# A change to a kernel

A Trainium2 kernel in Tile. Each change is traced through the code before it is run; then its result is given, and at the end why.

## The inputs

From the reference program:

~~~python
D_MODEL = 1024
BATCH = 1
SEQ = 512
DEPTH = 1
NSA_HEADS = 8
NSA_KV_HEADS = 2
NSA_GROUP = NSA_HEADS // NSA_KV_HEADS
NSA_HEAD_DIM = 128
CMP_BLOCK = 32
CMP_STRIDE = 16
CMP_HIDDEN = 256
SEL_BLOCK = 64
SEL_TOPK = 16
WINDOW = 512
NSA_Q_BLOCK = 64
MLA_HEADS = 8
MLA_Q_RANK = 384
MLA_KV_RANK = 256
MLA_NOPE_DIM = 128
MLA_ROPE_DIM = 64
MLA_QK_DIM = MLA_NOPE_DIM + MLA_ROPE_DIM
MLA_V_DIM = 128
MLA_Q_BLOCK = 128
D_FF = 2816
CONV_WIDTH = 3
ROPE_THETA = 10000.0
NORM_EPS = 1e-6
NEG_INF = -1e30
SEL_FORCE = 1e9
W_NSA_Q = NSA_HEADS * NSA_HEAD_DIM
W_NSA_KV = NSA_KV_HEADS * NSA_HEAD_DIM
IN_SPLITS = (W_NSA_Q,
             W_NSA_KV, W_NSA_KV,
             W_NSA_KV, W_NSA_KV,
             W_NSA_KV, W_NSA_KV,
             3 * NSA_HEADS,
             MLA_Q_RANK, MLA_KV_RANK,
             MLA_ROPE_DIM,
             2 * D_MODEL)
IN_WIDTH = sum(IN_SPLITS)
IN_OFFSETS = tuple(int(v) for v in np.cumsum(IN_SPLITS)[:-1])
~~~

The reference program's inputs, by name, type and shape:

~~~text
x: float32 [1, 512, 1024]
c: float32 [1, 1024]
w_ada: float32 [1, 1024, 6144]
b_ada: float32 [1, 6144]
attn_norm: float32 [1, 1024]
ffn_norm: float32 [1, 1024]
w_in: float32 [1, 1024, 5336]
nsa_q_norm: float32 [1, 128]
nsa_kc_norm: float32 [1, 128]
nsa_ks_norm: float32 [1, 128]
nsa_kw_norm: float32 [1, 128]
cmp_k_pe: float32 [1, 32, 128]
cmp_k_w1: float32 [1, 4096, 256]
cmp_k_w2: float32 [1, 256, 128]
cmp_v_pe: float32 [1, 32, 128]
cmp_v_w1: float32 [1, 4096, 256]
cmp_v_w2: float32 [1, 256, 128]
mla_cq_norm: float32 [1, 384]
mla_ckv_norm: float32 [1, 256]
w_uq: float32 [1, 384, 1536]
w_ukv: float32 [1, 256, 2048]
mla_q_norm: float32 [1, 192]
mla_k_norm: float32 [1, 192]
w_o: float32 [1, 1024, 1024]
w_up: float32 [1, 1024, 5632]
w_conv: float32 [1, 3, 5632]
b_conv: float32 [1, 5632]
w_down: float32 [1, 2816, 1024]
~~~

## The kernel

This version passes the check below. Parts that the changes do not touch are left out, as marked.

~~~python
from contextlib import ExitStack
import numpy as np
import concourse.bass as bass
import concourse.tile as tile
from concourse import mybir
from concourse._compat import with_exitstack
from concourse.masks import make_identity
F32 = mybir.dt.float32
F32R = mybir.dt.float32r
BF16 = mybir.dt.bfloat16
AF = mybir.ActivationFunctionType
ALU = mybir.AluOpType
AX = mybir.AxisListType
P = 128
S = 512
D = 1024
NT = S // P
KD = D // P
HD = 128
EPS = 1e-6
NEG = -1e30
BIG_F = 3e38
DFF = 2816
NF = DFF // P
O_Q, O_KC, O_VC, O_KS, O_VS, O_KW, O_VW = 0, 1024, 1280, 1536, 1792, 2048, 2304
O_NG, O_CQ, O_CKV, O_KR, O_BG = 2560, 2584, 2968, 3224, 3288
QK = 192
TABW = 1665
RD = 64
LATE = (0, 1, 1, 1, 2, 2, 2, 3, 3, 4, 5, 6, 7, 8, 9, 9, 9)
X_ACT = ((0, 0, 1, 1), (1, 1, 1, 1))
# ... lines 32 to 38 left out
):
    nc = tc.nc
    vec, act, pool, pe = nc.vector, nc.scalar, nc.gpsimd, nc.tensor
    dma = nc.sync.dma_start
    dma2 = nc.gpsimd.dma_start
    const = ctx.enter_context(tc.tile_pool(name="const", bufs=1))
    big = ctx.enter_context(tc.tile_pool(name="big", bufs=1))
    wp = ctx.enter_context(tc.tile_pool(name="wp", bufs=1))
    pj = ctx.enter_context(tc.tile_pool(name="pj", bufs=1))
    sm = ctx.enter_context(tc.tile_pool(name="sm", bufs=4))
    ps = ctx.enter_context(tc.tile_pool(name="ps", bufs=2, space=bass.MemoryType.PSUM))
    W_PRIO = [-50]
    def priority(offset):
        def deco(fn):
            def run(*a, **k):
                with tc.high_priority(offset=offset()):
                    return fn(*a, **k)
            return run
        return deco
    BANKS = {"S": 2, "T": 2, "O": 1, "G": 2, "F": 1}
    def bank(tag):
        return ps.tile([P, 512], F32, name="ps" + tag, tag=tag, bufs=BANKS[tag])
    BIG = {"hT": 16, "U": 8, "KV": 6, "KS": 2, "cq": 10, "q": 4, "ml": 12}
    def slot(tag, name, dtype=F32):
        n = 544 if tag == "KS" else 512
        return big.tile([P, n], dtype, name=name, tag=tag, bufs=BIG[tag])
    def f(ap):
        return ap.bitcast(F32)
    def split(hi, lo, src):
        act.activation(hi, src, AF.Copy)
        vec.tensor_sub(lo, src, f(hi))
    def mm(o, lhsT, rhs, start, stop, pin=False):
        ins = pe.matmul(o, lhsT, rhs, start=start, stop=stop, skip_group_check=True)
        if pin:
            tc.keep_in_program_order(ins)
    def mm3(o, ah, al, bh, bl, start, stop, pin=False):
        mm(o, ah, bh, start, False, pin)
        mm(o, ah, bl, False, False, pin)
        mm(o, al, bh, False, stop, pin)
    def raw_unit():
        return wp.tile([P, 512], F32, name="wr", tag="wr", bufs=5)
    @priority(lambda: W_PRIO[0])
    def load_w(segs, k0, kk, raw=None, tag=None):
        n = sum(g[2] for g in segs)
        assert kk * n <= 512
        raw = raw_unit() if raw is None else raw
        if tag:
            wh, wl = slot(tag, "wh", F32R), slot(tag, "wl", F32R)
        else:
            wh = wp.tile([P, 512], F32R, name="wh", tag="wh", bufs=4)
            wl = wp.tile([P, 512], F32R, name="wl", tag="wl", bufs=4)
        rv, hv, lv = (a[:, :kk * n].rearrange("p (k n) -> p k n", k=kk) for a in (raw, wh, wl))
        at = 0
        for src, c0, m in segs:
            dma(rv[:, :, at:at + m],
                src[k0 * P:(k0 + kk) * P, c0:c0 + m].rearrange("(k p) n -> p k n", p=P))
            at += m
        split(wh[:, :kk * n], wl[:, :kk * n], raw[:, :kk * n])
        return hv, lv
    def gemv_step(acc, w, k, init):
        if k == 0 and init:
            vec.tensor_scalar(acc, w, csil[:, 0:1], None, op0=ALU.mult)
        else:
            vec.scalar_tensor_tensor(acc, w, csil[:, k:k + 1], acc, op0=ALU.mult, op1=ALU.add)
    def gemv(acc, c0, init, ks=range(KD)):
        for k in ks:
            w = raw_unit()
            dma(w, w_ada[k * P:(k + 1) * P, c0:c0 + 512])
            gemv_step(acc, w, k, init)
    def rstd(o, ss, n, shape):
        ms = sm.tile(list(shape), F32, name="ms", tag="ms")
        vec.tensor_scalar(ms, ss, 1.0 / n, EPS, op0=ALU.mult, op1=ALU.add)
        nh = neghalf[:shape[0]]
        nh = nh.to_broadcast(list(shape)) if len(shape) == 2 else nh.unsqueeze(2).to_broadcast(list(shape))
        pool.tensor_tensor(o, ms, nh, op=ALU.pow)
    ident = const.tile([P, P], F32, name="ident")
    make_identity(nc, ident)
    neghalf = const.tile([P, 1], F32, name="neghalf")
    vec.memset(neghalf, -0.5)
    one = pj.tile([P, 512], F32, name="one", tag="t1")[:, 0:P]
    vec.memset(one, 1.0)
    onesr = const.tile([P, P], F32R, name="onesr")
    vec.tensor_copy(onesr, one)
    ones = f(onesr)
    fold = const.tile([P, 64], F32, name="fold")
# ... lines 124 to 127 left out
    colA = const.tile([P, 64], F32, name="colA")
    colB = const.tile([P, 76], F32, name="colB")
    gcol = const.tile([P, 1], F32, name="gcol")
    qcol = const.tile([P, 1], F32, name="qcol")
    csil = const.tile([P, KD], F32, name="csil")
    cw = const.tile([P, 4, 2 * NF], F32, name="cw")
    pe_t = colB[:, 12:76]
    mA = const.tile([P, KD], F32, name="mA")
    mS = const.tile([P, KD], F32, name="mS")
    fA = const.tile([P, KD], F32, name="fA")
    fS = const.tile([P, KD], F32, name="fS")
    maskr = const.tile([P, 512], BF16, name="maskr")
    tabs = const.tile([P, TABW], F32, name="tabs")
    CT, ST = tabs[:, 0:512], tabs[:, 512:1024]
    mC = tabs[:, 1024:1280].rearrange("p (t d) -> p t d", t=NT)
    mSn = tabs[:, 1280:1536].rearrange("p (t d) -> p t d", t=NT)
    maskc = tabs[:, 1536:1664].rearrange("p (t n) -> p t n", t=NT)
    rowc = tabs[:, 1664:1665]
    rowg = const.tile([P, 384], F32, name="rowg")
    g_mk, g_mq = rowg[:, 0:RD], rowg[:, RD:2 * RD]
    g_k = rowg[:, P:3 * P].rearrange("p (a d) -> p a d", a=2)
    gates = const.tile([P, 24, NT], F32, name="gates")
    krr = const.tile([P, NT, RD], F32, name="krr")
    krp = const.tile([P, NT, 2, RD], F32, name="krp")
    sskr = const.tile([P, NT], F32, name="sskr")
    kch = const.tile([P, 64], F32R, name="kch")
    kcl = const.tile([P, 64], F32R, name="kcl")
    vc3 = const.tile([96, 2, HD], F32R, name="vc3")
    hTh, hTl = [], []
    cqT, ckvT = [], []
    def gemm256(segs, post, tag="G", side=None, per=0):
        lh, ll = hTh, hTl
        bs = [bank(tag), bank(tag)]
        for u in range(4):
            wh, wl = load_w(segs, 2 * u, 2)
            for kk in range(2):
                k = 2 * u + kk
                for t in range(NT):
                    ts = slice(t * P, (t + 1) * P)
                    mm3(bs[t // 2][:, (t % 2) * 256:(t % 2 + 1) * 256], lh[k][:, ts], ll[k][:, ts],
                        wh[:, kk, :], wl[:, kk, :], t % 2 == 0 and k == 0, k == KD - 1)
            for _ in range(per):
                next(side, None)
        for th in range(2):
            post(th, bs[th])
    def rope_2x2(b, th, gain, m, name, C_t, S_t):
        qg = pj.tile([P, 512], F32, name=name, tag="qg")
        vec.tensor_mul(qg.rearrange("p (t e) -> p t e", t=m), b.rearrange("p (t e) -> p t e", t=m), gain)
        a1 = pj.tile([P, 512], F32, name="a1", tag="t1")
        a2 = pj.tile([P, 512], F32, name="a2", tag="t2")
# ... lines 178 to 181 left out
        vec.tensor_tensor(
            a2.rearrange("p (t h x d) -> p t h x d", t=2, h=2, x=2),
            bass.AP(tensor=qg.tensor, offset=qg.offset + 64,
                    ap=[qg.ap[0], [256, 2], [128, 2], [-64, 2], [1, 64]]),
            bass.AP(tensor=sv.tensor, offset=sv.offset, ap=[sv.ap[0], [HD, 2], [0, 2], [64, 2], [1, 64]]),
            op=ALU.mult)
        vec.tensor_add(a1, a1, a2)
        return a1
    def sumsq(b, dst):
        n = b.shape[-1]
        sq = pj.tile([P, QK], F32, name="sq", tag="sqs")
        act.activation(sq[:, 0:n], b, AF.Square, accum_out=dst)
    KV = {}
    def kv_group(g, s1=None, s2=None, tag="G"):
        Kt = {}
        for br in range(2):
            tg = ("KS", "KV")[br]
            Kt[br] = (slot(tg, f"Kh{br}", F32R), slot(tg, f"Kl{br}", F32R))
        if g:
            act.activation(Kt[0][0][:, 0:32], f(kch[:, 32:64]), AF.Copy)
            act.activation(Kt[0][1][:, 0:32], f(kcl[:, 32:64]), AF.Copy)
        KV[g] = (Kt, [])
        tabl = []
        def post_k(th, b):
            if not tabl:
                for src in (rope_c, rope_s):
                    tt_ = raw_unit().rearrange("p (t d) -> p t d", t=NT)
                    dma(tt_, src)
                    tabl.append(tt_)
            s4 = sm.tile([P, 4], F32, name="s4")
            for i in range(4):
                sumsq(b[:, i * HD:(i + 1) * HD], s4[:, i:i + 1])
            r4 = sm.tile([P, 4], F32, name="r4")
# ... lines 215 to 217 left out
            kn = pj.tile([P, 512], F32, name="kn", tag="qg")
            vec.tensor_mul(kn.rearrange("p (a d) -> p a d", a=4), a.rearrange("p (a d) -> p a d", a=4),
                           r4.unsqueeze(2).to_broadcast([P, 4, HD]))
            tr = bank("F")
            for br in range(2):
                for tt in range(2):
                    pe.transpose(tr[:, (br * 2 + tt) * P:(br * 2 + tt + 1) * P],
                                 kn[:, (tt * 2 + br) * P:(tt * 2 + br + 1) * P], ident)
            for br in range(2):
                cs = slice(th * 256 + 32 * (1 - br), (th + 1) * 256 + 32 * (1 - br))
                split(Kt[br][0][:, cs], Kt[br][1][:, cs], tr[:, br * 256:(br + 1) * 256])
        gemm256([(w_in, O_KS + g * P, P), (w_in, O_KW + g * P, P)], post_k, tag, s1, 4 if s1 else 0)
        V = KV[g][1]
        def post_v(th, b):
            vh, vl = slot("KV", f"Vh{th}", F32R), slot("KV", f"Vl{th}", F32R)
            split(vh, vl, b)
            V.append((vh, vl))
        gemm256([(w_in, O_VS + g * P, P), (w_in, O_VW + g * P, P)], post_v, "G", s2, 4 if s2 else 0)
    NQ = {}
    def q_head(h):
# ... lines 238 to 243 left out
        qg = pj.tile([P, 512], F32, name="qgT", tag="qg")
        act.activation(qg, b, AF.Copy, scale=qcol)
        sq = pj.tile([P, 512], F32, name="sqT", tag="t1")
# ... lines 247 to 250 left out
        rq = sm.tile([P, NT], F32, name="rq", tag="rq")
        rstd(rq, sb[:, 0:NT], HD, [P, NT])
        a2 = pj.tile([P, 512], F32, name="a2", tag="t2")
        vec.tensor_mul(a2[0:64, :], qg[64:128, :], ST[64:128, :])
        vec.tensor_mul(a2[64:128, :], qg[0:64, :], ST[0:64, :])
        a1 = pj.tile([P, 512], F32, name="a1", tag="t1")
        vec.tensor_mul(a1, qg, CT)
        vec.tensor_add(a1, a1, a2)
        qh, ql = slot("q", "qh", F32R), slot("q", "ql", F32R)
        split(qh, ql, a1)
        nrq = sm.tile([P, NT], F32, name="nrq", tag="nrq")
        vec.tensor_scalar(nrq, rq, -1.0, None, op0=ALU.mult)
        NQ[h] = (qh, ql, rq, nrq)
    MQ = {}
    def mla_q_pair(p):
# ... lines 266 to 268 left out
        ss = sm.tile([P, 2, NT], F32, name="ssm", tag="ssm")
        rq = sm.tile([P, 2, NT], F32, name="rm", tag="rm")
        sl = [load_w([(w_uq, p * 384, 384)], k, 1) for k in range(3)]
        for th in range(2):
            qn = pj.tile([P, 2, 2, HD], F32, name="qn", tag="qn")
            qr = pj.tile([P, 2, 2, RD], F32, name="qr", tag="qr")
            for tt in range(2):
# ... lines 276 to 278 left out
                for k in range(3):
                    wh, wl = sl[k]
                    mm3(b[:, 0:384], cqT[k][0][:, ts], cqT[k][1][:, ts], wh[:, 0, :], wl[:, 0, :],
                        k == 0, k == 2)
                bv = b[:, 0:384].rearrange("p (h e) -> p h e", h=2)
                for h in range(2):
                    sumsq(bv[:, h, :], ss[:, h, t:t + 1])
                act.activation(qn[:, tt], bv[:, :, 0:HD], AF.Copy)
                vec.tensor_mul(qr[:, tt], bv[:, :, HD:QK], g_mq[:, None, :].to_broadcast([P, 2, RD]))
            a12 = pj.tile([P, 512], F32, name="a12", tag="t1")
            a1, a2 = a12[:, 0:256], a12[:, 256:512]
            cv = mC[:, 2 * th:2 * th + 2, :].unsqueeze(2).to_broadcast([P, 2, 2, RD])
            vec.tensor_tensor(a1.rearrange("p (t h d) -> p t h d", t=2, h=2), qr, cv, op=ALU.mult)
            sv = mSn[:, 2 * th:2 * th + 2, :]
            vec.tensor_tensor(
                a2.rearrange("p (t h x d) -> p t h x d", t=2, h=2, x=2),
                bass.AP(tensor=qr.tensor, offset=qr.offset + 32,
                        ap=[qr.ap[0], [128, 2], [64, 2], [-32, 2], [1, 32]]),
                bass.AP(tensor=sv.tensor, offset=sv.offset, ap=[sv.ap[0], [RD, 2], [0, 2], [32, 2], [1, 32]]),
                op=ALU.mult)
            a3 = pj.tile([P, 512], F32, name="a3", tag="t2")
            vec.tensor_tensor(a3.rearrange("p (a u d) -> p a u d", a=4, u=2),
                              a1.rearrange("p (a d) -> p a d", a=4).unsqueeze(2).to_broadcast([P, 4, 2, RD]),
                              a2.rearrange("p (a d) -> p a d", a=4).unsqueeze(2).to_broadcast([P, 4, 2, RD]), op=ALU.add)
            cs = slice(th * 256, (th + 1) * 256)
            tr = bank("F")
            for h in range(2):
                for tt in range(2):
                    pe.transpose(tr[:, (h * 2 + tt) * P:(h * 2 + tt + 1) * P], qn[:, tt, h, :], ident)
            for h in range(2):
                tv = tr[:, h * 256:(h + 1) * 256]
                act.activation(qnh[h][:, cs], tv, AF.Copy, scale=gcol)
                vec.scalar_tensor_tensor(qnl[h][:, cs], tv, gcol, f(qnh[h][:, cs]), op0=ALU.mult, op1=ALU.subtract)
            tr = bank("F")
            for h in range(2):
# ... lines 314 to 316 left out
            act.activation(qst[th], tr, AF.Copy)
            vec.tensor_sub(qst[th][RD:P], tr[RD:P], f(qst[th][RD:P]))
        rstd(rq.rearrange("p h t -> p (h t)"), ss.rearrange("p h t -> p (h t)"), QK, [P, 8])
        nrq = sm.tile([P, 2, NT], F32, name="nrm", tag="nrm")
        vec.tensor_scalar(nrq, rq, -1.0, None, op0=ALU.mult)
        MQ[p] = (qnh, qnl, qst, nrq)
    MK = {}
    def mla_kv(h):
        knh, knl = slot("ml", "knh", F32R), slot("ml", "knl", F32R)
        krh, krl = slot("ml", "krh", F32R), slot("ml", "krl", F32R)
        vh, vl = slot("ml", "vh", F32R), slot("ml", "vl", F32R)
        wh, wl = load_w([(w_ukv, h * 256, 256)], 0, 2)
        kraw = pj.tile([P, NT, HD], F32, name="kraw", tag="qn")
        ss = sm.tile([P, NT], F32, name="ssk", tag="ssk")
        for th in range(2):
            b = bank("G")
            for tt in range(2):
                t = 2 * th + tt
                ts = slice(t * P, (t + 1) * P)
                for k in range(2):
                    mm3(b[:, tt * 256:(tt + 1) * 256], ckvT[k][0][:, ts], ckvT[k][1][:, ts], wh[:, k, :], wl[:, k, :],
                        tt == 0 and k == 0, k == 1)
            bv = b.rearrange("p (t e) -> p t e", t=2)
            t2 = slice(2 * th, 2 * th + 2)
            for tt in range(2):
                sumsq(bv[:, tt, 0:HD], ss[:, 2 * th + tt:2 * th + tt + 1])
            act.activation(kraw[:, t2, :], bv[:, :, 0:HD], AF.Copy)
            v2 = slice(th * 256, (th + 1) * 256)
            split(vh[:, v2].rearrange("p (t d) -> p t d", t=2), vl[:, v2].rearrange("p (t d) -> p t d", t=2),
                  bv[:, :, HD:256])
        tot = sm.tile([P, NT], F32, name="tot", tag="tot")
        vec.tensor_add(tot, ss, sskr)
        rk = sm.tile([P, NT], F32, name="rk", tag="rk")
        rstd(rk, tot, QK, [P, NT])
        vec.tensor_mul(kraw, kraw, rk.unsqueeze(2).to_broadcast([P, NT, HD]))
        vec.tensor_tensor(krp, krr.unsqueeze(2).to_broadcast([P, NT, 2, RD]),
                          rk.unsqueeze(2).unsqueeze(3).to_broadcast([P, NT, 2, RD]), op=ALU.mult)
        tr = bank("F")
        for t in range(NT):
            pe.transpose(tr[:, t * P:(t + 1) * P], kraw[:, t, :], ident)
        split(knh, knl, tr)
        tr = bank("F")
        for t in range(NT):
            pe.transpose(tr[:, t * P:(t + 1) * P], krp[:, t].rearrange("p a d -> p (a d)"), ident)
        act.activation(krh, tr, AF.Copy)
        vec.tensor_sub(krl[0:RD], tr[0:RD], f(krh[0:RD]))
        MK[h] = (knh, knl, krh, krl, vh, vl)
    with tc.tile_pool(name="p1", bufs=1) as p1:
        x8 = [p1.tile([P, 4, 512], F32, name=f"x{t}", tag="x8", bufs=2) for t in range(2)]
        xt = [[x8[t // 2][:, (t % 2) * 2 + i, :] for i in range(2)] for t in range(NT)]
        qs = [slot("q", f"qs{i}") for i in range(4)]
        rowsA = p1.tile([64, P], F32, name="rowsA")
        dma(rowsA, vec_a)
# ... lines 370 to 375 left out
        cth = sm.tile([P, KD], F32, name="cth")
# ... lines 377 to 379 left out
        ssh = sm.tile([P, NT, 2], F32, name="ssh")
        ssx = sm.tile([P, NT], F32, name="ssx")
        rsx = sm.tile([P, NT], F32, name="rsx")
        for t in range(NT):
            for i in range(2):
                if i:
                    scr = pj.tile([P, 512], F32, name="scr", tag="t2")
                    vec.tensor_tensor_reduce(scr, xt[t][i], xt[t][i], 1.0, 0.0, ALU.mult, ALU.add, ssh[:, t, i:i + 1])
                else:
                    scr = pj.tile([P, 512], F32, name="scr", tag="qg")
# ... lines 390 to 395 left out
        def x_half(i):
            for t in range(NT):
                if X_ACT[i][t]:
                    act.activation(xt[t][i], xt[t][i], AF.Copy, scale=rsx[:, t:t + 1])
                else:
                    vec.tensor_scalar(xt[t][i], xt[t][i], rsx[:, t:t + 1], None, op0=ALU.mult)
            for k in range(4 * i, 4 * i + 4):
                tr = bank("T")
                for t in range(NT):
                    pe.transpose(tr[:, t * P:(t + 1) * P], xt[t][i][:, (k % 4) * P:(k % 4 + 1) * P], ident)
                xk = slot("KV", f"xnT{k}") if k < 6 else slot("KS", f"xnT{k}")[:, 0:512]
                act.activation(xk, tr, AF.Copy)
                xnT.append(xk)
        x_half(0)
        ACC = {}
        def mod_acc(j):
            if j % 2 == 0:
                acc = slot("U", "acc")
                for k in range(KD):
                    a = slot("ml", "ada")
                    dma(a.rearrange("p (s n) -> p s n", s=2),
                        w_ada[k * P:(k + 1) * P, 0:2 * D].rearrange("p (s n) -> p s n", s=2)[:, :, j * P:(j + 2) * P])
                    gemv_step(acc, a, k, True)
                for i in range(2):
                    ACC[j + i] = [acc[:, s * 256 + i * P:s * 256 + (i + 1) * P] for s in range(2)]
        def mod_cols(j):
            b = bank("T")
            for s in range(2):
                mm(b[:, s:s + 1], ACC[j][s], ones[:, 0:1], True, True)
            vec.tensor_add(mS[:, j:j + 1], b[:, 0:1], colA[:, 16 + j:17 + j])
            bp = sm.tile([P, 1], F32, name="bp")
            vec.scalar_tensor_tensor(bp, b[:, 1:2], 1.0, colA[:, 24 + j:25 + j], op0=ALU.add, op1=ALU.add)
            vec.tensor_mul(mA[:, j:j + 1], bp, colA[:, 8 + j:9 + j])
        rowsB = p1.tile([76, P], F32, name="rowsB")
# ... lines 430 to 437 left out
        def late_load(i):
            for dst, src in late[LATE[i]:LATE[i + 1]]:
                tc.keep_in_program_order(dma(dst, src))
# ... lines 441 to 443 left out
        def prep(k):
            mod_acc(k)
            mod_cols(k)
            wk[k] = (load_w([(w_in, O_NG, 408)], k, 1, slot("cq", "wr1")),
                     load_w([(w_in, O_KC, 384)], k, 1, slot("cq", "wr2")))
            late_load(k)
            h = pj.tile([P, 512], F32, name="h", tag="t1")
            act.activation(h, xnT[k], AF.Identity, scale=mA[:, k:k + 1], bias=mS[:, k:k + 1])
            hh, hl = slot("hT", f"hTh{k}", F32R), slot("hT", f"hTl{k}", F32R)
            split(hh, hl, h)
            hTh.append(hh)
            hTl.append(hl)
# ... lines 456 to 476 left out
        gt = p1.tile([P, NT, 24], F32, name="gt")
        cqn, ckvn = [], []
        for t in range(NT):
            b = bA[t]
            act.activation(gt[:, t, :], b[:, 0:24], AF.Tanh, scale=0.5)
            s1 = sm.tile([P, 1], F32, name="s1")
            sq = pj.tile([P, 512], F32, name="sq", tag="t2")
            act.activation(sq[:, 0:384], b[:, 24:408], AF.Square, accum_out=s1)
            r1 = sm.tile([P, 1], F32, name="r1")
# ... lines 486 to 504 left out
        for g in range(2):
            b = bF[g]
            a1 = pj.tile([P, 512], F32, name="a1", tag="t1")
            a2 = pj.tile([P, 512], F32, name="a2", tag="t2")
# ... lines 509 to 519 left out
        for t in range(NT):
            b = bB[t]
            s1 = sm.tile([P, 1], F32, name="s1")
            sq = pj.tile([P, 512], F32, name="sq", tag="t2")
            act.activation(sq[:, 0:256], b[:, 0:256], AF.Square, accum_out=s1)
            act.activation(sq[:, 256:320], b[:, 256:320], AF.Square, accum_out=sskr[:, t:t + 1])
            r1 = sm.tile([P, 1], F32, name="r1")
# ... lines 527 to 554 left out
        def compress(src, off, w1, w2, done):
            H = bank("O")
            for b in range(2):
                X = p1.tile([P, 16, P], F32R, name="X", tag="x8", bufs=2)
# ... lines 559 to 571 left out
            hs = pj.tile([P, 512], F32, name="hs", tag="qn")
# ... lines 573 to 576 left out
            th = pj.tile([P, 512], F32, name="th", tag="kr")
# ... lines 578 to 586 left out
        def done_k(o):
            sq = pj.tile([P, 512], F32, name="sqc", tag="qn")
            sqv = sq[0:32, 0:256].rearrange("p (g d) -> p g d", g=2)
            act.activation(sqv, o, AF.Square)
            s2 = sm.tile([32, 2], F32, name="s2c")
            vec.reduce_sum(s2, sqv, axis=AX.X)
            r2 = sm.tile([32, 2], F32, name="r2c")
            rstd(r2, s2, HD, [32, 2])
            kn = pj.tile([P, 512], F32, name="kcn", tag="kr")
# ... lines 596 to 600 left out
            kt = pj.tile([P, 512], F32, name="kct", tag="kr")
# ... lines 602 to 605 left out
        def done_v(o):
            act.activation(vc3[0:32], o, AF.Copy)
            act.activation(vc3[32:64], o, AF.Copy)
            vec.tensor_sub(vc3[64:96], o, f(vc3[0:32]))
# ... lines 610 to 614 left out
        for _ in cv:
            pass
    def gate_acc(acc, c0, i):
        vec.memset(acc, 0.0)
        dma2(acc[0:1, :], b_ada[0:1, c0 + i * 512:c0 + (i + 1) * 512])
        gemv(acc, c0 + i * 512, False)
    def gate_out(row, acc, i):
        b = bank("F")
        ah, al = (pj.tile([P, 512], F32R, name=n, tag=g) for n, g in (("gh", "t1"), ("gl", "t2")))
        split(ah, al, acc)
        mm(b, onesr, ah, True, False)
        mm(b, onesr, al, False, True)
        act.activation(row[:, i * 512:(i + 1) * 512], b, AF.Copy, scale=0.5)
    BG, UT = {}, {}
    W_PRIO[0] = -50
    q_head(0)
    with tc.tile_pool(name="p2", bufs=1) as p2:
        def bgate(i):
            b = bank("G")
            for u in range(2):
                wh, wl = load_w([(w_in, O_BG + i * P, P)], 4 * u, 4)
                for kk in range(4):
                    k = 4 * u + kk
                    mm3(b, wh[:, kk, :], wl[:, kk, :], hTh[k], hTl[k], k == 0, k == KD - 1)
            g = p2.tile([P, 512], F32, name="bg", tag="bg", bufs=2)
            act.activation(g, b, AF.Tanh, scale=0.5)
            BG[i] = g
        @priority(lambda: 100)
        def pv(O, first, hf, PT, V):
            PTh, PTl = PT
            a = 2 * hf
            c0 = hf * 256
            for j in range(a + 2):
                vh, vl = V(j)
                if j <= a:
                    o, r = O[:, c0:c0 + 256], slice(j * 256, (j + 1) * 256)
                else:
                    o, r = O[:, c0 + P:c0 + 256], slice((a + 1) * 256, (a + 1) * 256 + P)
                mm3(o, vh, vl, PTh[:, r], PTl[:, r], first and j == 0, j == a + 1)
        def half(hf, qk, V, nrq, gate, O, first, sc=None):
            a = 2 * hf
            nt = ((a + 1) * P, (a + 2) * P)
            off = (0, nt[0])
            Pt = p2.tile([P, 896], F32, name="Pt", tag="Pt", bufs=2)
            nm = sm.tile([P, 2], F32, name="nm", tag="nm")
            Sb = []
            for x2 in range(2):
                i = a + x2
                n = nt[x2]
                b = bank("S")
                o = 32 if sc is not None and i < 3 else 0
                ko = 0 if o or sc is None else 32
                ts = slice(i * P, (i + 1) * P)
                for e, (q, k) in enumerate(qk):
                    mm(b[:, 0:o + n], q(ts), k[:, ko:ko + o + n], e == 0, e == len(qk) - 1)
                    if ko:
                        mm(b2[:, 416:448], q(ts), k[:, 0:32], False, e == len(qk) - 1)
                if sc is not None:
                    vec.tensor_add(sc[:, i, :], b2[:, 416:448] if ko else b[:, 0:32], maskc[:, i, :])
                b2, b = b, b[:, o:o + n]
                vec.tensor_tensor_reduce(b, b, maskr[:, S - n:S], nrq[:, i:i + 1], BIG_F, ALU.add, ALU.min, nm[:, x2:x2 + 1])
                Sb.append(b)
            sums = sm.tile([P, 2], F32, name="sums", tag="sums")
            for x2 in range(2):
                i = a + x2
                act.activation(Pt[:, off[x2]:off[x2] + nt[x2]], Sb[x2], AF.Exp,
                               bias=nm[:, x2:x2 + 1], scale=-1.0, accum_out=sums[:, x2:x2 + 1])
            r = sm.tile([P, 2], F32, name="r", tag="r")
            vec.reciprocal(r, sums)
            if gate is not None:
                vec.tensor_mul(r, r, gate[:, a:a + 2])
            for x2 in range(2):
                v = Pt[:, off[x2]:off[x2] + nt[x2]]
                if gate is None or x2 == 0:
                    act.activation(v, v, AF.Copy, scale=r[:, x2:x2 + 1])
                else:
                    vec.tensor_scalar(v, v, r[:, x2:x2 + 1], None, op0=ALU.mult)
            blocks = []
            for j in range(a + 2):
                for x2 in range(2):
                    if j <= a + x2:
                        blocks.append(off[x2] + j * P)
            PTh = p2.tile([P, 896], F32R, name="PTh", tag="PTh", bufs=2)
            PTl = p2.tile([P, 896], F32R, name="PTl", tag="PTl", bufs=2)
            for b0 in range(0, len(blocks), 4):
                bl = blocks[b0:b0 + 4]
                tr = bank("T")
                for e, o in enumerate(bl):
                    pe.transpose(tr[:, e * P:(e + 1) * P], Pt[:, o:o + P], ident)
                cs = slice(b0 * P, (b0 + len(bl)) * P)
                split(PTh[:, cs], PTl[:, cs], tr[:, 0:len(bl) * P])
            pv(O, first, hf, (PTh, PTl), V)
        def cmp_lane(h, sc, O, i0, i1):
            g, rq = h // 4, NQ[h][2][:, i0:i1]
            n = i1 - i0
            nm = sm.tile([P, NT], F32, name="nmc", tag="nmc")[:, 0:n]
            vec.tensor_reduce(nm, sc[:, i0:i1, :], axis=AX.X, op=ALU.max, negate=True)
            nb = sm.tile([P, NT], F32, name="nbc", tag="nbc")[:, 0:n]
            vec.tensor_mul(nb, nm, rq)
            sums = sm.tile([P, NT], F32, name="sumc", tag="sumc")[:, 0:n]
            pc = sm.tile([P, NT, 32], F32, name="pc", tag="pc", bufs=1)[:, 0:n, :]
            for i in range(n):
                act.activation(pc[:, i, :], sc[:, i0 + i, :], AF.Exp, bias=nb[:, i:i + 1], scale=rq[:, i:i + 1],
                               accum_out=sums[:, i:i + 1])
            r = sm.tile([P, NT], F32, name="rc", tag="rc")[:, 0:n]
            vec.reciprocal(r, sums)
            vec.tensor_mul(r, r, gates[:, 3 * h, i0:i1])
            p3 = sm.tile([P, NT, 3, 32], F32, name="p3", tag="p3", bufs=1)[:, 0:n]
            vec.tensor_tensor(p3, pc.unsqueeze(2).to_broadcast([P, n, 3, 32]),
                              r.unsqueeze(2).unsqueeze(3).to_broadcast([P, n, 3, 32]), op=ALU.mult)
            tr = bank("T")
            for i in range(n):
                pe.transpose(tr[0:96, i * P:(i + 1) * P], p3[:, i].rearrange("p a n -> p (a n)"), ident)
            pt = p2.tile([P, 896], F32R, name="pt", tag="PTh", bufs=2)[0:96, 0:n * P]
            act.activation(pt, tr[0:96, 0:n * P], AF.Copy)
            vec.tensor_sub(pt[32:64], tr[32:64, 0:n * P], f(pt[32:64]))
            mm(O[:, i0 * P:i1 * P], vc3[:, g, :], pt, False, True)
        def nsa_half(h, hf, O, sc):
            qh, ql, _, nrq = NQ[h]
            Kt, V = KV[h // 4]
            for br in range(2):
                kh, kl = Kt[br]
                def vf(j, br=br):
                    s = slice((j % 2) * 256 + br * P, (j % 2) * 256 + (br + 1) * P)
                    return V[j // 2][0][:, s], V[j // 2][1][:, s]
                qf = [lambda ts, q=q: q[:, ts] for q in (qh, ql)]
                half(hf, [(qf[0], kh), (qf[0], kl), (qf[1], kh)], vf, nrq, gates[:, 3 * h + 1 + br, :], O, hf == 0 and br == 0,
                     None if br else sc)
                if not br and (hf or h == 7):
                    cmp_lane(h, sc, O, 2 * hf if h == 7 else 0, 2 * hf + 2)
        def mla_half(h, hf, O):
            qnh, qnl, qst, nrq = MQ[h // 2]
            knh, knl, krh, krl, vh, vl = MK[h]
            g = h % 2
            qn = [lambda ts, q=q: q[:, ts] for q in (qnh[g], qnl[g])]
            qr = [lambda ts, r=r: qst[hf][r, g * 256 + ts.start % 256:g * 256 + ts.start % 256 + P] for r in (slice(0, P), slice(0, RD))]
            half(hf, [(qn[0], knh), (qn[0], knl), (qn[1], knh), (qr[0], krh), (qr[1], krl[0:RD])],
                 lambda j: (vh[:, j * P:(j + 1) * P], vl[:, j * P:(j + 1) * P]), nrq[:, h % 2, :], None, O, hf == 0)
        def nsa_head(h):
            O = bank("O")
            sc = sm.tile([P, NT, 32], F32, name="sc", tag="sc", bufs=1)
            nsa_half(h, 0, O, sc)
            nsa_half(h, 1, O, sc)
            return O
        def mla_head(h):
            O = bank("O")
            mla_half(h, 0, O)
            mla_half(h, 1, O)
            return O
        def gemv_cols(acc, c0, dst, plus1):
            bcols = bank("F")
            for i in range(4):
                mm(bcols[:, i:i + 1], acc[:, i * P:(i + 1) * P], ones[:, 0:1], True, True)
            bc = colA[:, 16 + c0 // P:20 + c0 // P]
            if plus1:
                vec.scalar_tensor_tensor(dst, bcols[:, 0:4], 1.0, bc, op0=ALU.add, op1=ALU.add)
            else:
                vec.tensor_add(dst, bcols[:, 0:4], bc)
        def comb_a(h, Oa, cs=slice(0, S)):
            if h not in UT:
                UT[h] = slot("U", f"u{h}")
            vec.scalar_tensor_tensor(UT[h][:, cs], BG[h][:, cs], 1.0, Oa[:, cs], op0=ALU.add, op1=ALU.mult)
        def comb_b(h, Ob, cs=slice(0, S)):
            t2 = pj.tile([P, 512], F32, name="c2", tag="kr")[:, cs]
            vec.scalar_tensor_tensor(t2, BG[8 + h][:, cs], 1.0, Ob[:, cs], op0=ALU.add, op1=ALU.mult)
            vec.tensor_add(UT[h][:, cs], UT[h][:, cs], t2)
        ga = const.tile([P, D], F32, name="ga", tag="grow")
        for h in range(7):
# ... lines 783 to 785 left out
                mla_q_pair(h // 2)
            bgate(h)
            if h == 3:
                kv_group(1)
            q_head(h + 1)
            comb_a(h, Oa)
            bgate(8 + h)
            comb_b(h, mla_head(h))
            if h < 6:
                acc = p2.tile([P, 512], F32, name="acc2", tag="acc2")
                if h < 4:
                    c0, dst = ((3 * D, fS), (4 * D, fA))[h // 2]
                    c0 += (h % 2) * 512
                    gemv(acc, c0, True)
                    gemv_cols(acc, c0, dst[:, 4 * (h % 2):4 * (h % 2) + 4], h >= 2)
                else:
                    gate_acc(acc, 2 * D, h - 4)
                    gate_out(ga, acc, h - 4)
        vec.tensor_mul(fA, fA, colB[:, 0:8])
        Oa, Ob = bank("O"), bank("F")
        mla_kv(7)
        sc = sm.tile([P, NT, 32], F32, name="sc", tag="sc", bufs=1)
        bgate(7)
        bgate(15)
        for hf in range(2):
            cs = slice(hf * 256, (hf + 1) * 256)
            nsa_half(7, hf, Oa, sc)
            comb_a(7, Oa, cs)
            mla_half(7, hf, Ob)
            comb_b(7, Ob, cs)
    with tc.tile_pool(name="p3", bufs=1) as p3:
        uh, ul = [], []
        for h in range(8):
            tg = "cq" if h < 5 else "KV"
            a, b = slot(tg, f"uh{h}", F32R), slot(tg, f"ul{h}", F32R)
            for cs in ((slice(0, 256), slice(256, 512)) if h == 7 else (slice(0, 512),)):
                split(a[:, cs], b[:, cs], UT[h][:, cs])
            uh.append(a)
            ul.append(b)
        x2 = [[slot("U", f"x2_{t}{i}") for i in range(2)] for t in range(NT)]
        for t in range(NT):
            for i in range(2):
                dma2(x2[t][i], x[t * P:(t + 1) * P, i * 512:(i + 1) * 512])
        h2h = [slot("hT", f"h2h{k}", F32R) for k in range(KD)]
        h2l = [slot("hT", f"h2l{k}", F32R) for k in range(KD)]
        def norm2(th):
            xn = []
            for tt in range(2):
                t = 2 * th + tt
                hv = [p3.tile([P, 512], F32, name="xn", tag="xn", bufs=4) for _ in range(2)]
                s2 = sm.tile([P, 2], F32, name="s2")
                for i in range(2):
                    act.activation(hv[i], x2[t][i], AF.Square, accum_out=s2[:, i:i + 1])
                s1 = sm.tile([P, 1], F32, name="s1")
                vec.tensor_add(s1, s2[:, 0:1], s2[:, 1:2])
                r1 = sm.tile([P, 1], F32, name="r1")
                rstd(r1, s1, D, [P, 1])
                for i in range(2):
                    vec.tensor_scalar(hv[i], x2[t][i], r1, None, op0=ALU.mult)
                xn.append(hv)
            cs = slice(th * 256, (th + 1) * 256)
            for k2 in range(4):
                tr = bank("T")
# ... lines 849 to 852 left out
                hf = pj.tile([P, 512], F32, name="hf", tag="t2")
                for kk in range(2):
                    k = 2 * k2 + kk
                    hs = slice(kk * 256, (kk + 1) * 256)
                    vec.tensor_scalar(hf[:, hs], tr[:, hs], fA[:, k:k + 1], fS[:, k:k + 1], op0=ALU.mult, op1=ALU.add)
                    split(h2h[k][:, cs], h2l[k][:, cs], hf[:, hs])
        for th in range(2):
            for nb in range(4):
                cs = slice(nb * 256, (nb + 1) * 256)
                b = bank("G")
                for u in range(4):
                    wh, wl = load_w([(w_o, nb * 256, 256)], 2 * u, 2)
                    for kk in range(2):
                        k = 2 * u + kk
                        for tt in range(2):
                            t = 2 * th + tt
                            ts = slice(t * P, (t + 1) * P)
                            mm3(b[:, tt * 256:(tt + 1) * 256], uh[k][:, ts], ul[k][:, ts], wh[:, kk, :],
                                wl[:, kk, :], tt == 0 and k == 0, k == KD - 1)
                y = pj.tile([P, 512], F32, name="y", tag="t1")
# ... lines 873 to 880 left out
        gf = const.tile([P, D], F32, name="gf", tag="grow")
        FF = {}
        def ff_load(i, tag=None):
            FF[i] = [(bank(("OF" if i == 2 else "GS")[hv]), [load_w([(w_up, (hv * NF + i) * P, P)], 4 * u, 4, None, tag) for u in range(2)])
                     for hv in range(2)]
        def ff_mm(i, hs=slice(0, S)):
            for b, ws in FF[i]:
                for k in range(KD):
                    wh, wl = ws[k // 4]
                    mm3(b[:, hs], wh[:, k % 4, :], wl[:, k % 4, :], h2h[k][:, hs], h2l[k][:, hs],
                        k == 0 and hs.start == 0, k == KD - 1)
# ... lines 892 to 896 left out
        for i in range(NF):
# ... lines 898 to 902 left out
            for half_, (b, ws) in enumerate(ff):
                j = half_ * NF + i
                v = p3.tile([P, 512], F32, name="cv", tag="xn", bufs=4)
# ... lines 906 to 911 left out
            th = pj.tile([P, 512], F32, name="sg", tag="t1")
# ... lines 913 to 915 left out
            if 2 * i < len(tags):
                ah, al = (p3.tile([P, 512], F32R, name=n, tag="a8", bufs=8) if tags[2 * i] == "a8" else
                          slot(tags[2 * i], n, F32R)[:, 0:512] for n in ("ah", "al"))
            else:
                ah = pj.tile([P, 512], F32R, name="axh", tag="qg")
                al = pj.tile([P, 512], F32R, name="axl", tag="kr")
            split(ah, al, th)
            aT.append((ah, al))
            if i in (4, 10):
                acc = p3.tile([P, 512], F32, name="acc3", tag="acc3")
# ... lines 926 to 928 left out
        for nh in range(2):
# ... lines 930 to 938 left out
            for t in range(NT):
                y = pj.tile([P, 512], F32, name="yo", tag=("t1", "t2")[t % 2])
# ... lines 941 to 945 left out
def _shape_constants():
    pos = np.arange(S, dtype=np.float32)
    def cs(dim):
        half = dim // 2
        inv = (10000.0 ** (-np.arange(half, dtype=np.float64) * 2.0 / dim)).astype(np.float32)
        ang = (pos[:, None] * inv[None, :]).astype(np.float64)
        return np.cos(ang).astype(np.float32), np.sin(ang).astype(np.float32)
    def tok(a):
        return np.ascontiguousarray(a.reshape(NT, P, -1).transpose(1, 0, 2))
# ... lines 955 to 974 left out
_ORDER = ['x', 'w_ada', 'b_ada', 'w_in', 'cmp_k_w1', 'cmp_v_w1', 'w_uq', 'w_ukv', 'w_o', 'w_up', 'w_down',
# ... lines 976 to 978 left out
    def rows(*names):
        return np.concatenate([g[n].reshape(-1, P) for n in names], 0)
# ... lines 981 to 995 left out
def kernel(**inputs):
# ... lines 997 to 999 left out
    arrays, args = {}, []
    for name, a in _arrays(inputs).items():
        arrays[f"in_{name}_dram"] = a
        args.append(nc.dram_tensor(f"in_{name}_dram", a.shape, mybir.dt.from_np(a.dtype), kind="ExternalInput").ap())
    args.append(nc.dram_tensor("out_0_dram", (S, D), F32, kind="ExternalOutput").ap())
# ... lines 1005 to 1009 left out
~~~

## The check

Each version is built for the chip and then run in the instruction-level simulator with its race detector on. The run must end, and the outputs must be finite and agree with the reference within bounds. A version can fail by a data race, a semaphore race, a deadlock, NaN or inf, wrong values, a read of memory that it has not written, or a refusal by the build. The simulator fills memory that was never written with NaN and refuses most reads of bytes that still belong to an earlier tile. Tile gives a tile its slot at its first write; tiles of one tag take their slots in the order in which the code first writes them, while other ready work may be reordered; a deadlock over slots is found when the kernel is built. The race detector takes semaphore waits and drains, with what follows from them, as order. Queue order serves between TensorE's matmuls and transposes, except in the row-tile case below; on another engine it does not order a compute instruction's write after an earlier compute instruction's read, whatever the distance. It also counts as data races, when nothing orders them, two engines on one PSUM bank and 32-partition quadrant, reads included; two matmuls from different row tiles of one tiling mode into one bank and quadrant; and two Pool instructions in which different Q7 cores both read or both write the same 16 partitions, the cores being counted from each operand's start partition. A wait on an engine's compute instruction covers its earlier compute instructions. Most reads of SBUF or PSUM bytes last written under another tensor's name are refused, padding included.

## Change 1, to the kernel above

~~~diff
--- before.py
+++ after.py
@@ -651,7 +651,19 @@
                 else:
                     o, r = O[:, c0 + P:c0 + 256], slice((a + 1) * 256, (a + 1) * 256 + P)
                 mm3(o, vh, vl, PTh[:, r], PTl[:, r], first and j == 0, j == a + 1)
-        def half(hf, qk, V, nrq, gate, O, first, sc=None):
+        HEAD_BLOCKS = (((0, 0), (0, 1), (1, 1)), ((1, 2), (1, 3), (0, 2), (0, 3), (2, 2), (2, 3), (3, 3)))
+        HEAD_AT = {1: (256, 384), 2: (896, 256), 3: (1152, 128)}
+        @priority(lambda: 100)
+        def pv_head(O, first, PT, V):
+            for j in range(NT):
+                vh, vl = V(j)
+                if j == 0:
+                    ph, pl = (bass.AP(tensor=t.tensor, offset=t.offset, ap=[t.ap[0], [640, 2], [1, 256]]) for t in PT)
+                else:
+                    at, n = HEAD_AT[j]
+                    ph, pl = (t[:, at:at + n] for t in PT)
+                mm3(O[:, j * P:S], vh, vl, ph, pl, first and j == 0, j == NT - 1)
+        def half(hf, qk, V, nrq, gate, O, first, sc=None, PT=None):
             a = 2 * hf
             nt = ((a + 1) * P, (a + 2) * P)
             off = (0, nt[0])
@@ -689,20 +701,25 @@
                     act.activation(v, v, AF.Copy, scale=r[:, x2:x2 + 1])
                 else:
                     vec.tensor_scalar(v, v, r[:, x2:x2 + 1], None, op0=ALU.mult)
-            blocks = []
-            for j in range(a + 2):
-                for x2 in range(2):
-                    if j <= a + x2:
-                        blocks.append(off[x2] + j * P)
-            PTh = p2.tile([P, 896], F32R, name="PTh", tag="PTh", bufs=2)
-            PTl = p2.tile([P, 896], F32R, name="PTl", tag="PTl", bufs=2)
+            if PT is None:
+                order = [(j, a + x2) for j in range(a + 2) for x2 in range(2) if j <= a + x2]
+                PTh = p2.tile([P, 1280], F32R, name="PTh", tag="PTh", bufs=2)
+                PTl = p2.tile([P, 1280], F32R, name="PTl", tag="PTl", bufs=2)
+                to = 0
+            else:
+                order = HEAD_BLOCKS[hf]
+                PTh, PTl = PT
+                to = hf * 384
+            blocks = [off[i - a] + j * P for j, i in order]
             for b0 in range(0, len(blocks), 4):
                 bl = blocks[b0:b0 + 4]
                 tr = bank("T")
                 for e, o in enumerate(bl):
                     pe.transpose(tr[:, e * P:(e + 1) * P], Pt[:, o:o + P], ident)
-                cs = slice(b0 * P, (b0 + len(bl)) * P)
+                cs = slice(to + b0 * P, to + (b0 + len(bl)) * P)
                 split(PTh[:, cs], PTl[:, cs], tr[:, 0:len(bl) * P])
+            if PT is not None:
+                return
             pv(O, first, hf, (PTh, PTl), V)
         def cmp_lane(h, sc, O, i0, i1):
             g, rq = h // 4, NQ[h][2][:, i0:i1]
@@ -725,41 +742,55 @@
             tr = bank("T")
             for i in range(n):
                 pe.transpose(tr[0:96, i * P:(i + 1) * P], p3[:, i].rearrange("p a n -> p (a n)"), ident)
-            pt = p2.tile([P, 896], F32R, name="pt", tag="PTh", bufs=2)[0:96, 0:n * P]
+            pt = p2.tile([P, 1280], F32R, name="pt", tag="PTh", bufs=2)[0:96, 0:n * P]
             act.activation(pt, tr[0:96, 0:n * P], AF.Copy)
             vec.tensor_sub(pt[32:64], tr[32:64, 0:n * P], f(pt[32:64]))
             mm(O[:, i0 * P:i1 * P], vc3[:, g, :], pt, False, True)
-        def nsa_half(h, hf, O, sc):
+        def pair_of_pt():
+            return [p2.tile([P, 1280], F32R, name=n, tag=n, bufs=2) for n in ("PTh", "PTl")]
+        def nsa_args(h, br):
             qh, ql, _, nrq = NQ[h]
             Kt, V = KV[h // 4]
+            kh, kl = Kt[br]
+            def vf(j):
+                s = slice((j % 2) * 256 + br * P, (j % 2) * 256 + (br + 1) * P)
+                return V[j // 2][0][:, s], V[j // 2][1][:, s]
+            qf = [lambda ts, q=q: q[:, ts] for q in (qh, ql)]
+            return [(qf[0], kh), (qf[0], kl), (qf[1], kh)], vf, nrq, gates[:, 3 * h + 1 + br, :]
+        def nsa_half(h, hf, O, sc):
             for br in range(2):
-                kh, kl = Kt[br]
-                def vf(j, br=br):
-                    s = slice((j % 2) * 256 + br * P, (j % 2) * 256 + (br + 1) * P)
-                    return V[j // 2][0][:, s], V[j // 2][1][:, s]
-                qf = [lambda ts, q=q: q[:, ts] for q in (qh, ql)]
-                half(hf, [(qf[0], kh), (qf[0], kl), (qf[1], kh)], vf, nrq, gates[:, 3 * h + 1 + br, :], O, hf == 0 and br == 0,
-                     None if br else sc)
-                if not br and (hf or h == 7):
-                    cmp_lane(h, sc, O, 2 * hf if h == 7 else 0, 2 * hf + 2)
-        def mla_half(h, hf, O):
+                half(hf, *nsa_args(h, br), O, hf == 0 and br == 0, None if br else sc)
+                if not br:
+                    cmp_lane(h, sc, O, 2 * hf, 2 * hf + 2)
+        def mla_args(h, hf):
             qnh, qnl, qst, nrq = MQ[h // 2]
             knh, knl, krh, krl, vh, vl = MK[h]
             g = h % 2
             qn = [lambda ts, q=q: q[:, ts] for q in (qnh[g], qnl[g])]
             qr = [lambda ts, r=r: qst[hf][r, g * 256 + ts.start % 256:g * 256 + ts.start % 256 + P] for r in (slice(0, P), slice(0, RD))]
-            half(hf, [(qn[0], knh), (qn[0], knl), (qn[1], knh), (qr[0], krh), (qr[1], krl[0:RD])],
-                 lambda j: (vh[:, j * P:(j + 1) * P], vl[:, j * P:(j + 1) * P]), nrq[:, h % 2, :], None, O, hf == 0)
+            return ([(qn[0], knh), (qn[0], knl), (qn[1], knh), (qr[0], krh), (qr[1], krl[0:RD])],
+                    lambda j: (vh[:, j * P:(j + 1) * P], vl[:, j * P:(j + 1) * P]), nrq[:, h % 2, :], None)
+        def mla_half(h, hf, O):
+            half(hf, *mla_args(h, hf), O, hf == 0)
         def nsa_head(h):
             O = bank("O")
             sc = sm.tile([P, NT, 32], F32, name="sc", tag="sc", bufs=1)
-            nsa_half(h, 0, O, sc)
-            nsa_half(h, 1, O, sc)
+            for br in range(2):
+                args = nsa_args(h, br)
+                PT = pair_of_pt()
+                for hf in range(2):
+                    half(hf, *args, O, False, None if br else sc, PT)
+                pv_head(O, br == 0, PT, args[1])
+                if not br:
+                    cmp_lane(h, sc, O, 0, NT)
             return O
         def mla_head(h):
             O = bank("O")
-            mla_half(h, 0, O)
-            mla_half(h, 1, O)
+            PT = pair_of_pt()
+            for hf in range(2):
+                args = mla_args(h, hf)
+                half(hf, *args, O, False, None, PT)
+            pv_head(O, True, PT, args[1])
             return O
         def gemv_cols(acc, c0, dst, plus1):
             bcols = bank("F")
~~~

### Trace

1. The diff, in order.
 - Adds `HEAD_BLOCKS`, `HEAD_AT` and `pv_head`: one PV pass over all of bank O, from PT tiles 1280 columns wide.
 - `half` gains `PT`. Block order and the column base `to` depend on it, and with `PT` given it returns before `pv`.
 - Tags `PTh` and `PTl` widen from 896 to 1280 F32R columns, two buffers each.
 - `cmp_lane`'s `pt`, tag `PTh`, widens likewise.
 - New `pair_of_pt`, `nsa_args` and `mla_args`. `nsa_half` and `mla_half` use them and call `cmp_lane` per half.
 - `nsa_head` loops branch first and half second. `mla_head` runs two halves, then one `pv_head`.

2. Does the packing match what `pv_head` reads? With hf=0, `to`=0 and (j,i) = (0,0), (0,1), (1,1) fill columns 0, 128 and 256. With hf=1, `to`=384: (1,2) lands at 384, (1,3) at 512, (0,2) at 640, (0,3) at 768, (2,2) at 896, (2,3) at 1024, (3,3) at 1152. The end is 1280. For j=0 the pattern `[[640, 2], [1, 256]]` takes 0..255 and 640..895, which is i=0,1,2,3. For j=1, 256..639 holds i=1,2,3. For j=2, 896..1151 holds i=2,3. For j=3, 1152..1279 holds i=3. Outputs `O[:, j*P:S]` are 512, 384, 256 and 128 wide, so the counts agree and every column read has been written.

3. Are the source offsets in `Pt` right? At hf=1, `off=(0, 384)`. (1,2) gives 128, (1,3) gives 512, (0,2) gives 0, (0,3) gives 384, (2,2) gives 256, (2,3) gives 640, (3,3) gives 768. The last block ends at 896, the width of `Pt`. Groups of 4 and 3 write 384..895 and 896..1279. At hf=0, `off=(0, 128)` gives 0, 128 and 256. Correct.

4. PSUM flags. For br=0, the first matmul at j=0 starts and covers all 512 columns, clearing the bank's bits and then setting them. Every later matmul adds, as does `cmp_lane`'s `mm(O[:, i0*P:i1*P], ..., False, True)`, which comes after that start in code. For br=1, `first` is False and the products add. `mla_head` passes True once. The sums are as before.

5. Does `nsa_half` change for head 7? The printed head loop is `range(7)`, and head 7 calls `nsa_half` directly. Its old condition `hf or h == 7` was always true and the range was `2*hf` to `2*hf+2`, the same as now. Its `half` call uses local PT tiles, `to`=0 and the old order. The expression `off[i - a] + j * P` equals the old one.

6. Argument binding. `half(hf, *args, O, False, None if br else sc, PT)` fills qk, V, nrq, gate, O, first, sc, PT. In `mla_args` the `qr` lambdas close over that call's own hf. `args[1]` for V does not depend on hf. The i=3 score path still reads `b2`, set at i=2 in the same half.

7. Can the slots block? The `PTh` order in an NSA head is branch 0, `pt`, branch 1, two slots. Branch 0's last reader is its `pv_head`, coded before `pt` is written. Branch 1's first write needs branch 0's slot, whose readers come earlier. `PTl` has two users per NSA head. O is written first in `pv_head`, after the previous head's combine in code. No use waits on a later one.

8. Operand of the j=0 matmul: F32R, SBUF, partitions from dim 0, 512 moving columns, one 2 KiB bank written. The output is flat and the moving operand is 2 by 256. Equal counts suit the hardware; whether the builder compares shapes is not printed.

9. Space in p2. The growth is 384*4*2*2 = 6144 bytes per partition, so the total needs adding, each tile rounded to 32 bytes.
 - const: ident 512, neghalf 32, onesr 512, fold 256, colA 256, colB 320, gcol, qcol and csil 96, cw 704, mA to fS 128, maskr 1024, tabs 6688, rowg 1536, gates 384, krr 1024, krp 2048, sskr 32, kch and kcl 512, vc3 1024, grow 4096. Sum 21184.
 - big: 16+8+6+10+4+12 = 56 slots of 2048 = 114688, plus two KS of 2176 = 4352. Sum 119040.
 - wp: 5+4+4 = 13 of 2048 = 26624.
 - pj: t1, t2, qg, kr and qn 10240, qr 1024, sqs 768. Sum 12032.
 - sm: pc 512, p3 1536, sc 512, plus 28 small tags at 4*32 = 3584. Sum 6144.
 Outer pools: 185024 bytes.

10. p2 before: bg 4096, Pt 7168, PTh 7168, PTl 7168, acc2 2048 = 27648. The total is 212672. The Trainium skill's SBUF page gives 224 KiB active less 16 KiB of descriptor scratch, about 208 KiB usable on trn2. The old kernel fits with 448 bytes spare, so sum and limit agree.

11. p2 after: 4096 + 7168 + 10240 + 10240 + 2048 = 33792. The total is 218816, which is 5696 above what is usable. Could the estimate be too high? Dropping all 3584 bytes of small sm tags leaves 215232, still over. Left-out lines can only add tiles. No pool or buffer count shrinks in the diff. p1 is closed before p2 opens and is not counted. All of big stays open, since its pool is entered on the outer stack. p3 as a cross-check: xn 8192, a8 16384, acc3 2048 = 26624, which fits the same remainder.

12. Weighing. Indices, accumulation, argument binding and slot order close by the quoted lines. The widened `PTh` and `PTl` do not fit beside the outer pools, and that is settled while memory is laid out, before any instruction runs. The shape question in step 8 would also surface at build. The forecast is a refusal for lack of SBUF space. The remaining doubt is the exact usable limit of this build.

Verdict before the run: the build refuses it (chance of passing: 15 in 100).

### Result

The version was refused by the build.

~~~text
ValueError: Not enough space for pool "p2" with 33 kb per partition, max_allocated=0 in MemoryType.SB. There was 27.15625 kb per partition left
  Pool allocated at kernel.py:631
  line 1037, in kernel: tile_hybrid_layer(tc, *args)
~~~

## Trying a fix

Steps 9 to 11 found this: pool "p2" asks for step 11's 33792 bytes, the message's 33 kb, against 27.15625 kb (27808 bytes) left. At least 5984 bytes must go. One `PTl` buffer returns 5120; hosting `acc2` in the existing `kr` slot returns 2048.

~~~diff
--- before.py
+++ after.py
@@ -705,5 +705,5 @@
                 order = [(j, a + x2) for j in range(a + 2) for x2 in range(2) if j <= a + x2]
                 PTh = p2.tile([P, 1280], F32R, name="PTh", tag="PTh", bufs=2)
-                PTl = p2.tile([P, 1280], F32R, name="PTl", tag="PTl", bufs=2)
+                PTl = p2.tile([P, 1280], F32R, name="PTl", tag="PTl", bufs=1)
                 to = 0
             else:
@@ -748,5 +748,5 @@
             mm(O[:, i0 * P:i1 * P], vc3[:, g, :], pt, False, True)
         def pair_of_pt():
-            return [p2.tile([P, 1280], F32R, name=n, tag=n, bufs=2) for n in ("PTh", "PTl")]
+            return [p2.tile([P, 1280], F32R, name=n, tag=n, bufs=c) for n, c in (("PTh", 2), ("PTl", 1))]
         def nsa_args(h, br):
             qh, ql, _, nrq = NQ[h]
@@ -824,5 +824,5 @@
             comb_b(h, mla_head(h))
             if h < 6:
-                acc = p2.tile([P, 512], F32, name="acc2", tag="acc2")
+                acc = pj.tile([P, 512], F32, name="acc2", tag="kr")
                 if h < 4:
                     c0, dst = ((3 * D, fS), (4 * D, fA))[h // 2]
~~~

The pool becomes 4096 + 7168 + 10240 + 5120 = 26624 bytes, 1184 below what is left; `kr` already holds 2048. Each `PTl` is last read by its own PV pass, before the next is written in code. `acc2` follows `comb_b`'s `c2` and is finished before the next head's. So no slot wait should close a cycle. What remains is a fault in the new PV pass that the refusal hid, such as its two-run moving operand. Chance of passing: 85 in 100.

The patched version passed the check.

The pass confirms that the pool now fits and that the single-pass PV survives the check; the patched version was not run on a chip. The patch cures the fault and keeps the change. By the printed sizes neither the single `PTl` buffer nor the move of `acc2` is enough alone. It gives up the second `PTl` buffer, and `acc2` now takes turns with `c2`. One `Pt` buffer instead of moving `acc2` would also fit by arithmetic, but is untested.

## Why change 1 failed

The deciding rule is that a pool must fit in what the pools still open leave. It comes from the message; the tile sizes come from the code. Before the change the 896-column tiles kept `p2` at 27648 B, inside that remainder by 160 B. That margin was the only protection, and the widening added 6144 B.

On a chip. The build refuses this version, so no program exists and nothing reaches a chip.

The trace in hindsight. The forecast was right, by the right cause. Steps 9 to 11 decided it.

Step 10 is false in "448 bytes spare": 27808 − 27648 is 160, so its sum and limit do not agree exactly. Step 11 is false in "5696 above": 33792 − 27808 is 5984. Step 1 is false where it says that `mla_half` calls `cmp_lane`: in the diff only `nsa_half` does among the two, and `mla_half` only passes `mla_args` to `half`. Neither of them uses `pair_of_pt`, which the step also lists as used. The verdict does not rest on this. The printed outer sum of 185024 B leaves about 28,000 B under a limit of about 208 KiB, slightly more than reported. The source of that gap is not printed.

The shape doubt in step 8 is settled: the patched version keeps `pv_head` with its flat output and 2 by 256 operand, and it was built and passed. The doubt about the usable limit is narrowed to the reported remainder.

To carry over. When a change widens the tiles of a tag, multiply the extra bytes per tile by the tag's buffers, add this for every widened tag to the pool's old size, and compare the total with what the already open pools leave. Here the old layout had only 160 B spare against 6144 B of growth.
